# A change to a kernel

A Trainium2 kernel in raw Bass. Each change is traced through the code before it is run; then its result is given, and at the end why.

## The inputs

From the reference program:

~~~python
D_MODEL = 1024
BATCH = 1
SEQ = 512
DEPTH = 1
D_PLE = 256
RWKV_WIDTH = D_MODEL // 2
RWKV_HEAD = 64
RWKV_HEADS = RWKV_WIDTH // RWKV_HEAD
DECAY_LORA = 64
AAA_LORA = 64
GATE_LORA = 128
GN_EPS = RWKV_HEAD * 1e-5
DIFF_WIDTH = D_MODEL // 2
DIFF_HEADS = 4
DIFF_HEAD_DIM = DIFF_WIDTH // DIFF_HEADS // 2
SUBLN_EPS = 1e-5
Q_BLOCK = 128
D_FF = 4 * D_MODEL
NORM_EPS = 1e-6
RWKV_COLS = 3 * RWKV_WIDTH + DECAY_LORA + AAA_LORA + GATE_LORA
ATTN_COLS = 3 * DIFF_WIDTH
GATE_COLS = 2 * D_MODEL
IN_COLS = RWKV_COLS + ATTN_COLS + GATE_COLS
PLE_DIM = 256
EPS = 1e-6
GLA_HEADS = 4
GLA_DK = D_MODEL // 2 // GLA_HEADS
GLA_DV = D_MODEL // GLA_HEADS
GLA_RANK = 16
GLA_TAU = 16.0
GLA_CHUNK = 64
GLA_QK_W = GLA_HEADS * GLA_DK
GLA_V_W = GLA_HEADS * GLA_DV
ATT_GROUPS = ((128, 1), (512, 4), (2048, 16))
ATT_HEADS_PER_GROUP = 4
ATT_HEAD_DIM = 128
N_ATT_GROUPS = len(ATT_GROUPS)
N_ATT_HEADS = N_ATT_GROUPS * ATT_HEADS_PER_GROUP
ATT_W = ATT_HEADS_PER_GROUP * ATT_HEAD_DIM
def setup_inputs(seed=0):
    out = dict(first_inputs(seed))
    for name, value in second_inputs(seed + 1).items():
        if name != "x":
            out[name + "_2"] = value
    return out
def setup_inputs(seed=0):
    import zlib
    import numpy as np
    out = dict(_drawn_inputs(seed))
    spreads = {}
    factors = {'rwkv_w2': 8.0,
     'rwkv_a0': 3.804,
     'rwkv_a2': 4.272,
     'rwkv_k_k': 6.357,
     'rwkv_k_a': 3.326,
     'rwkv_lnx_w': 3.485,
     'rwkv_lnx_b': 8.0,
     'lam_k1': 2.745,
     'lam_k2': 4.305,
     'norm_ple_g': 7.851,
     'ln1_2': 4.016,
     'b_a_2': 3.345,
     'gla_gn_2': 22.068,
     'ln2_2': 12.078,
     'ln3_2': 200.0,
     'ln_f_2': 22.675,
     'p_2': 8.0,
     'w_pp_2': 8.0,
     'w_pg_2': 8.0,
     'rel_bias_2': 6.071}
    for name, (base, spread) in spreads.items():
        noise = np.random.default_rng([zlib.crc32(name.encode()), seed]).standard_normal(out[name].shape)
        drawn = base * np.exp(spread * noise) if base else spread * noise
        out[name] = jnp.asarray(drawn.astype(out[name].dtype))
    for name, factor in factors.items():
        out[name] = (out[name] * factor).astype(out[name].dtype)
    return out
~~~

## The kernel

This version passes the check below. Parts that the changes do not touch are left out, as marked.

~~~python
import math
from contextlib import ExitStack
import numpy as np
import concourse.bass as bass
from concourse import mybir
F32 = mybir.dt.float32
F32R = mybir.dt.float32r
ALU = mybir.AluOpType
ACT = mybir.ActivationFunctionType
AX_X = mybir.AxisListType.X
P = 128
SEQ = 512
TT = SEQ // P
D = 1024
DT = D // P
RW = 512
RT = RW // P
NH = 8
HN = 64
CH = 64
NC = SEQ // CH
FF_T = 4 * D // P
FF_H = FF_T // 2
NRW = 14
RING = 4
BANKS = 8
TOGETHER = 3
LEVELS = (1, 2, 4, 8, 16, 32)
GATES = [(name, m) for m in range(DT) for name in ("ga", "gb")]
GATE_STEPS = (1, 4, 7, 10, 12, 14)
GATE_LEVELS = ((0, 2), (0, 4), (1, 3), (2, 2), (2, 4), (3, 3))
LAG = 2
NORM_EPS = 1e-6
DECAY = math.exp(-0.5)
LAMBDA_INIT = 0.8 - 0.6 * math.exp(0.0)
DILS = (1, 4, 16)
STRIDES = (1, 4, 4)
NEG = -1e30
RELW = 384
NWORK = 49
NSLAB = NWORK + 16 + 4 * RING
VEC = {}
_at = 0
for _name, _n in (("norm_mix_g", 8), ("rwkv_mu", 14), ("rwkv_w0", 4), ("rwkv_a0", 4), ("rwkv_k_k", 4),
                  ("rwkv_k_a", 4), ("rwkv_r_k", 4), ("rwkv_lnx_w", 4), ("rwkv_lnx_b", 4),
                  ("lam_q1", 1), ("lam_k1", 1), ("lam_q2", 1), ("lam_k2", 1), ("diff_subln_g", 1),
                  ("norm_mlp_g", 8), ("norm_ple_g", 8), ("final_norm_g", 8), ("ln1_2", 8),
                  ("b_a_2", 4), ("gla_gn_2", 8), ("ln2_2", 8), ("ln3_2", 8), ("ln_f_2", 8)):
    VEC[_name] = (_at, _n)
    _at += _n
NVEC = _at
CON = {}
# ... lines 53 to 57 left out
NCON = _at
def block_counts():
    return [("rwkv", 14), ("qk0", 2), ("v", 4), ("qk1", 6), ("gates", 16), ("pab", 8), ("out", 8), ("ff1", 16), ("ff2", 16), ("ff1b", 16),
            ("ff2b", 16), ("ple", 2), ("gate", 8),
            ("hk", 4), ("hq", 4), ("hv", 8), ("att0", 12), ("hr", 8), ("att", 24), ("gates2", 8), ("merge2", 20), ("out2", 8),
            ("ff1_2", 16), ("ff2_2", 16), ("ff1b_2", 16), ("ff2b_2", 16), ("ple2", 2), ("gate2", 8)]
def block_starts():
    at, out = 0, {}
    for name, n in block_counts():
        out[name] = at
        at += n
    out["end"] = at
    return out
BS = block_starts()
def job_order():
# ... lines 73 to 106 left out
    for m in range(DT):
        j += [("pa", m), ("pb", m)]
    j += tail_jobs(1)
    j += [("ha",)] + [("hk", i) for i in range(TOGETHER)]
# ... lines 111 to 134 left out
def level_gate(t, n):
    return [GATES[len(GATE_STEPS) + GATE_LEVELS.index((t, n))]] if (t, n) in GATE_LEVELS else []
def late_gates():
    return GATES[len(GATE_STEPS) + len(GATE_LEVELS):]
def group_jobs(g):
    if g == 3:
        return [("gg", i // 2) if i % 2 == 0 else None for i in range(2 * DT)]
    return ([("q2", g, i) for i in range(4)] + [("k2", g, i) for i in range(4)]
            + [("v2", g, e, t) for e in range(2) for t in range(TT)])
def tail_jobs(blk):
# ... lines 145 to 151 left out
    for half in range(2):
        j += [("f1", blk, half, i) for i in range(FF_H)]
        j += [("f2", blk, half, m) for m in range(DT)]
    j += [("pp", blk, m) for m in range(2)] + [("ss", first + 1)] + [("pp", blk, m) for m in range(2, DT)]
    j += [("pg", blk, m) for m in range(DT)] + [("ss", first + 2)]
    if blk == 1:
        j += [("ss", 4)]
    return j
def attention_jobs(units, names, comps, filler):
    s, t, o = names
    j = []
    for i in range(len(units) + LAG + 1):
        if i < len(units):
            j += [(s, *units[i], c) for c in range(comps)]
            j += filler[i]
        if LAG <= i < len(units) + LAG:
            j += [(t, *units[i - LAG])]
        if i > LAG:
            j += [(o, *units[i - LAG - 1])]
    return j
def weight_block(job):
# ... lines 173 to 177 left out
    if name in ("av", "hv"):
        return BS["v"] + 2 * at[0] if name == "av" else BS["hv"] + 4 * at[0] + 2 * at[1]
    if name in ("ga", "gb", "pa", "pb"):
        return (BS["gates"] + 2 * at[0] + "ab".index(name[1])) if name[0] == "g" else BS["pab"] + at[0]
    if name in ("at", "gt", "og"):
        start = BS["merge2"] + 5 * (at[0] // 2)
        return start + {"gt": at[0] % 2, "og": 2 + at[0] % 2, "at": 4}[name]
    if name in ("q2", "k2", "v2"):
        start = BS["att0"] if at[0] == 0 else BS["att"] + 12 * (at[0] - 1)
        return start + {"q2": at[1], "k2": 4 + at[1], "v2": 8 + 2 * at[1]}[name]
    if name in ("wo", "f1", "f2", "pp", "pg"):
        blk = "" if at[0] == 1 else "2"
        if name in ("f1", "f2"):
            start = BS[("ff1" if name == "f1" else "ff2") + ("b" if at[1] else "") + ("_2" if blk else "")]
            return start + at[2] * (1 if name == "f1" else 2)
        return BS[{"wo": "out", "pp": "ple", "pg": "gate"}[name] + blk] + (at[1] // 4 if name == "pp" else at[1])
    return None
def two_blocks(nc, stream, xT, pT, p2T, vecs, cons, dist, w2a2, g2, wha, wa2, relc, reltab, sel, scratch, spill, outT):
# ... lines 196 to 206 left out
    with ctx:
        def sb(name, shape):
            return ctx.enter_context(nc.sbuf_tensor(name, shape, F32))
        named = {}
        def sem(name):
            if name not in named:
                named[name] = ctx.enter_context(nc.semaphore(name))
            return named[name]
# ... lines 215 to 217 left out
        def at_tile(name, tile, shape, dtype=F32):
            return nc.alloc_sbuf_tensor_at(name, shape, dtype, offset=slab_at + tile * SEQ * 4)
        work = at_tile("work", 0, [P, NWORK, SEQ])
# ... lines 221 to 238 left out
        psum = [ctx.enter_context(nc.psum_tensor(f"bank{b}", [P, 512], F32)) for b in range(BANKS)]
# ... lines 240 to 245 left out
        def bank(job):
            return psum[place[job][0]]
        def nth(*job):
            return place[job][0]
        def computed(*job):
            b, use = place[job]
            return bank_full[b], use + 1
        def is_drained(*job):
            b, use = place[job]
            return bank_drained[b], use + 1
        def blocks_to(*job):
            return min(begun[job] + RING, BS["end"])
        def V(name, i=0):
            a = VEC[name][0] + i
            return vec[:, a:a + 1]
        def C(name, i=0):
            a, n = CON[name]
            return con[:, a + i * P:a + i * P + min(n, P)]
        def W(i):
            return work[:, i, :]
        def R(i):
            return work_r[:, i, :]
        OMU, OKA, G08 = 0, 14, 18
        LAMP, LAM, ELAM = 19, 21, 24
        NLAM, EPS = 30, 32
        EPSILONS = (NORM_EPS, 1e-5, HN * 1e-5)
# ... lines 272 to 278 left out
        TMP = 45
        WDAD, GD, TANH = 44, 48, 28
        SGD = w2a2_sb[:, :]
        FEAT = {0: KK0, 1: A0, 2: K0, 3: V0}
        OB = [44, 32, 33, 34]
        GB0 = 20
        Y0, G0 = 0, 39
        YL = 43
        ONES = C("ones")
        def tok(q, t):
            return W(39 + t if q == 3 else 36 + q)
        def shift_slot(i):
            return work[:, TMP:TMP + 3, :].rearrange("p a b -> p (a b)")[:, 513 * (i % 2):513 * (i % 2) + 513]
        def grp(tile):
            return tile.rearrange("p (m n) -> p m n", m=4)
        LT = [W(8), W(9)]
        QBT = [W(10), W(11)]
        MT = [W(TMP), W(TMP + 1)]
        QKT = [W(TMP + 2), W(TMP + 3)]
        TG = [bias[:, 0, :], bias[:, 1, :]]
        TTG = [bias[:, 2, :], bias[:, 3, :]]
        XG = [nr[:, 0, :], nr[:, 1, :]]
        def state_at(c):
            return (A0, 0) if c == 1 else (K0, c - 1)
        HQ0, HK0, E0, KTOK, HV, Z0, OG, CUMB = 0, 4, 8, 12, 16, 24, 28, 32
        STATE, SILU = 8, 16
        GROUP = [[4, 5, 6, 7, 36, 37, 38, 39, 40, 41, 42, 43], [0, 1, 2, 3, 8, 9, 10, 11, 12, 13, 14, 15]]
        OUTG = [[24, 25, 26, 27], [44, 0, 1, 2], [8, 9, 10, 11]]
        LR, HA = 12, 36
        OA_HI, OATT = 4, 24
        MERGED, MERGED_HI = 8, 36
        def aq(g, i):
            return W(GROUP[g % 2][i])
        def probs_tile(i, c):
            return (TMP + 2 * (i % 3) if i % 3 < 2 else GB0 + 6) + c
        def gate_home(job):
            return x[:, job[1], :] if job[0] == "ga" else W(GB0 + job[1])
        def perm(ap, g, n=SEQ):
            if STRIDES[g] == 1:
                return ap
            return ap.rearrange("p (i z) -> p z i", z=TT)
        def classed(ap, g):
            if STRIDES[g] == 1:
                return ap
            return ap.rearrange("p (z i) -> p z i", z=TT)
        units1 = [(hh, b) for hh in range(4) for b in range(TT)]
        units2 = {g: [(g, hh, t) for hh in range(4) for t in range(TT)] for g in range(3)}
        LATE_DMAS = {}
        block = ctx.enter_context(nc.Block())
        @block.sync
        def _(sp):
            def load(slot, index, used=None):
                if used is not None:
                    sp.wait_ge(ring_used, used)
                sp.dma_start(ring[:, slot, :, :].rearrange("p k n -> p (k n)"),
                             stream[index, :, :]).then_inc(ring_full[slot], 16)
            for s in range(RING):
                load(s, s)
            turns = (BS["end"] - RING) // RING
            with sp.Fori(1, turns + 1) as turn:
                for s in range(RING):
                    sp.wait_ge(ring_used, turn * RING + (s - RING + 1))
                    sp.dma_start(ring[:, s, :, :].rearrange("p k n -> p (k n)"),
                                 stream[bass.ds(turn * RING + s, 1), :, :].rearrange("a p n -> p (a n)")
                                 ).then_inc(ring_full[s], 16)
            for n in range(RING * (turns + 1), BS["end"]):
                load(n % RING, n, n - RING + 1)
            for m in range(DT):
                sp.wait_ge(sem("y_out"), m + 1)
                sp.dma_start(outT[m * P:(m + 1) * P, :], hf[:, m, :]).then_inc(sem("stored"), 16)
            sp.wait_ge(sem("stored"), 16 * DT)
        @block.gpsimd
        def _(pool):
            for m in range(DT):
                pool.wait_ge(sem("merged1"), m + 1)
                pool.dma_start(x[:, m, :], xT[m * P:(m + 1) * P, :]).then_inc(sem("x_again"), 16)
                pool.wait_ge(sem("x_again"), 16 * (m + 1))
            pool.wait_ge(*is_drained("wo", 1, DT - 1))
            pool.dma_start(work[:, 35:37, :], pT.rearrange("(k p) t -> p k t", p=P)).then_inc(sem("p_in"), 16)
            pool.dma_start(work[0:33, 32:35, 0:RELW], relc).then_inc(sem("relc_in"), 16)
            pool.dma_start(g2_sb[0:16, :], wa2).then_inc(sem("wa2_in"), 16)
            pool.dma_start(w2a2_sb[0:4, :], sel).then_inc(sem("sel_in"), 16)
            for c in range(12):
                pool.wait_ge(*is_drained("rel", c))
                pool.dma_start(scratch[c, 0:P * RELW].rearrange("(p n) -> p n", n=RELW),
                               work[:, 40 + c % 4, 0:RELW]).then_inc(sem(f"rel_out{c}"), 16)
            for c in range(12):
                g, hh = divmod(c, 4)
                pool.wait_ge(sem(f"rel_out{c}"), 16)
                skew = scratch[c, P - 1:P - 1 + P * (RELW - 1)].rearrange("(p n) -> p n", n=RELW - 1)
                if g == 0:
                    src, dst = skew[:, 0:2 * P], bias[:, hh // 2, 2 * P * (hh % 2):2 * P * (hh % 2 + 1)]
                else:
                    src, dst = skew[:, P:2 * P], bias[:, 1 + g, P * hh:P * (hh + 1)]
                pool.dma_start(dst, src).then_inc(sem(f"bias_in{g}"), 16)
            pool.wait_ge(sem("h4"), DT)
            pool.dma_start(spill.rearrange("(k p) t -> p k t", p=P), x[:, :, :]).then_inc(sem("x_out"), 16)
            pool.wait_ge(sem("x_out"), 16)
            for m in range(DT):
                pool.wait_ge(sem("merged2"), m + 1)
                pool.dma_start(x[:, m, :], spill[m * P:(m + 1) * P, :]).then_inc(sem("x_back"), 16)
                pool.wait_ge(sem("x_back"), 16 * (m + 1))
            pool.wait_ge(*is_drained("wo", 2, DT - 1))
            pool.dma_start(work[:, 35:37, :], p2T.rearrange("(k p) t -> p k t", p=P)).then_inc(sem("p2_in"), 16)
            pool.wait_ge(sem("p2_in"), 16)
        @block.tensor
        def _(pe):
            state = {"next": 0, "release": 0, "used": 0}
            def take(*job):
                assert order[state["next"]] == job, (order[state["next"]], job)
                state["next"] += 1
                b, use = place[job]
                if use:
                    pe.wait_ge(bank_drained[b], use)
                return psum[b]
            def finish(ins, *job):
                return ins.then_inc(bank_full[place[job][0]], 1)
            def have(index):
                pe.wait_ge(sem("split_lo"), index + 1)
            def mm(out, lhsT, rhs, start, stop, last=False):
                ins = pe.matmul(out, lhsT, rhs, start=start, stop=stop, skip_group_check=True)
                if state["release"] and not last:
                    state["release"] -= 1
                    ins.then_inc(ring_used, 1)
                return ins
            def done_with(n):
                state["release"] += n
            def project(job, rhs, k0=0, kn=8):
                index = weight_block(job)
                out = take(*job)
                have(index)
                s = index % RING
                for k in range(kn):
                    xk = rhs(k, 0)
                    mm(out[:, :], ring_hi[:, s, k0 + k, :], xk, k == 0, False)
                    mm(out[:, :], ring_lo[:, s, k0 + k, :], xk, False, False)
                for k in range(kn):
                    ins = mm(out[:, :], ring_hi[:, s, k0 + k, :], rhs(k, 1), False, k == kn - 1, k == kn - 1)
                ins.then_inc(bank_full[nth(*job)], 1)
            def plain(hi, lo):
                return lambda k, part: lo(k) if part else hi(k)
# ... lines 420 to 426 left out
                def tokens(part, k):
                    if stride == 1:
                        return part[:, k, t * P:(t + 1) * P]
                    return part[:, k, :].rearrange("p (i z) -> p z i", z=TT)[:, t, :]
# ... lines 431 to 438 left out
            def squares(n):
                out = take("ss", n)
                pe.wait_ge(sem("sq_added"), (DT - 1) * (n + 1))
                pe.matmul(out[:, :], ONES, nr[:, 1, :], start=True, stop=True,
                          skip_group_check=True).then_inc(bank_full[nth("ss", n)], 1)
# ... lines 444 to 458 left out
            def single(job, pairs, cols=SEQ, parts=P):
                for i, (out, lhsT, rhs, start, stop) in enumerate(pairs):
                    ins = mm(out, lhsT, rhs, start, stop, i == len(pairs) - 1)
                ins.then_inc(bank_full[nth(*job)], 1)
# ... lines 463 to 497 left out
            def scores1(hh, b):
                pe.wait_ge(*is_drained("qk", 2 * hh + 1))
                for c in range(2):
                    r = slice(64 * c, 64 * c + 64)
                    out = take("s", hh, b, c)
                    single(("s", hh, b, c), [(out[:, 0:(b + 1) * P], work[r, Q1 + hh, b * P:(b + 1) * P],
                                              work[r, K1 + hh, 0:(b + 1) * P], True, True)])
            def turn1(i, hh, b):
                pe.wait_ge(sem("attn1"), i + 1)
                out = take("t", hh, b)
                for kt in range(b + 1):
                    ins = pe.transpose(out[:, kt * P:(kt + 1) * P],
                                       W(probs_tile(i, 0))[:, kt * P:(kt + 1) * P], ident)
                ins.then_inc(bank_full[nth("t", hh, b)], 1)
            def values1(i, hh, b):
                pe.wait_ge(*is_drained("t", hh, b))
                out = take("o", hh, b)
                single(("o", hh, b), [(out[:, 0:P], work[:, V1 + kt, hh * P:(hh + 1) * P],
                                       nr[:, i % 2, kt * P:(kt + 1) * P], kt == 0, kt == b)
                                      for kt in range(b + 1)])
# ... lines 518 to 529 left out
            def turn_tile(q, t):
                out = take("tr", q, t)
                for m in range(RT):
                    ins = pe.transpose(out[:, m * P:(m + 1) * P],
                                       work[:, FEAT[q] + m, t * P:(t + 1) * P], ident)
                ins.then_inc(bank_full[nth("tr", q, t)], 1)
# ... lines 536 to 557 left out
            def feat(q0, g, m, t):
                return work[64 * g:64 * g + 64, q0 + m, t * P:(t + 1) * P]
# ... lines 560 to 645 left out
                def cell(q0, g, m, c):
                    return work[64 * g:64 * g + 64, q0 + m, c * CH:(c + 1) * CH]
# ... lines 648 to 687 left out
            for m in range(DT):
                project(("pa", m), plain(lambda k: R(OA_HI + k), lambda k: R(Y0 + k)), 0, 4)
                project(("pb", m), plain(lambda k: R(BO0 + k), lambda k: R(OB[k])), 4, 4)
                done_with(1)
            def rel(c):
                out = take("rel", c)
                single(("rel", c), [(out[:, 0:RELW], tab[0:33, c:c + 1].broadcast_to([33, P]),
                                     work[0:33, 32 + c // 4, 0:RELW], True, True)])
            def tail(blk):
                n0 = 1 if blk == 1 else 5
                for m in range(DT):
                    if m == 0:
# ... lines 700 to 702 left out
                if blk == 1:
                    pe.wait_ge(sem("relc_in"), 16)
                    pe.wait_ge(sem("tab_in"), 16)
                    for c in range(4):
                        rel(c)
                squares(n0)
                if blk == 1:
                    for c in range(4, 12):
                        rel(c)
                for half in range(2):
                    if half == 0:
                        project_together([("f1", blk, 0, i) for i in range(TOGETHER)], n0)
                    for i in range(0 if half else TOGETHER, FF_H):
                        project(("f1", blk, half, i), hk)
# ... lines 717 to 735 left out
                for m in range(DT):
                    project(("pp", blk, m), plain(lambda k: R(37 + k), lambda k: R((39, 44)[k])), 2 * (m % 4), 2)
                    if m % 4 == 3:
                        done_with(1)
                    if m == 1:
                        squares(n0 + 1)
                project_together([("pg", blk, m) for m in range(TOGETHER)], n0 + 1)
                for m in range(TOGETHER, DT):
                    project(("pg", blk, m), hk)
                    done_with(1)
                squares(n0 + 2)
            tail(1)
            squares(4)
# ... lines 749 to 776 left out
            def group_job(g, i):
                if g == 3:
                    if i % 2 == 0:
                        project(("gg", i // 2), hk)
                        done_with(1)
                elif i < 8:
                    project((("q2", "k2")[i // 4], g, i % 4), hk)
                    done_with(1)
                else:
                    project_tokens(("v2", g), i // 4 - 2, i % 4, STRIDES[g])
# ... lines 787 to 793 left out
                def hv(m, rows, a, b):
                    return work[rows, HV + 2 * t + m // 2, 256 * (m % 2) + a:256 * (m % 2) + b]
# ... lines 796 to 830 left out
            def scores2(g, m, t):
                wide = g == 0 and t > 0
                out = take("s2", g, m, t, 0)
                lo = (t - 1 if wide else t) * P
                single(("s2", g, m, t, 0), [(out[:, 0:(2 if wide else 1) * P], aq(g, m)[:, t * P:(t + 1) * P],
                                             aq(g, 4 + m)[:, lo:(t + 1) * P], True, True)])
            def turn2(i, g, m, t):
                pe.wait_ge(sem("attn2"), 16 * g + i + 1)
                out = take("t2", g, m, t)
                for kt in range(2 if g == 0 and t > 0 else 1):
                    ins = pe.transpose(out[:, kt * P:(kt + 1) * P],
                                       W(TMP + i % 4)[:, kt * P:(kt + 1) * P], ident)
                ins.then_inc(bank_full[nth("t2", g, m, t)], 1)
            def values2(i, g, m, t):
                pe.wait_ge(*is_drained("t2", g, m, t))
                kts = [t - 1, t] if g == 0 and t > 0 else [t]
                out = take("o2", g, m, t)
                single(("o2", g, m, t), [(out[:, 0:P], aq(g, 8 + kt)[:, m * P:(m + 1) * P],
                                          nr[:, i % 2, n * P:(n + 1) * P], n == 0, n == len(kts) - 1)
                                         for n, kt in enumerate(kts)])
# ... lines 851 to 890 left out
        def _(act):
# ... lines 892 to 901 left out
            def tick():
                count["step"] += 1
                return 1
            def f(out, in_, func, **kw):
                return nc.scalar.activation(out, in_, func, **kw)
            def split_hi(upto):
                for n in range(count["split"], upto):
                    act.wait_ge(ring_full[n % RING], 16 * (n // RING + 1))
                    f(ring_hi[:, n % RING, :, :], ring[:, n % RING, :, :], ACT.Copy).then_inc(sem("split_hi"), 1)
                count["split"] = max(count["split"], upto)
            def high(n, i):
                act.wait_ge(sem(f"f{n}"), i + 1)
                f(h_hi[:, i, :], W(TMP + i % 4), ACT.Copy).then_inc(sem(f"h{n}"), 1)
            def square(n, i):
                if i >= 4:
                    act.wait_ge(sem("sq_added"), (DT - 1) * n + max(i - 4, 1))
                f(W(TMP + i % 4), x[:, i, :], ACT.Square).then_inc(sem("sq"), 1)
            def inverse_roots(dst, jobs, size, eps, announce):
                for n, job in enumerate(jobs):
                    split_hi(blocks_to(*job))
                    act.wait_ge(*computed(*job))
                    f(dst(n), bank(job)[:, :], ACT.Ln, scale=1.0 / size,
                      bias=vx[:, EPS + eps:EPS + eps + 1]).then_inc(bank_drained[nth(*job)], 1)
                for n, job in enumerate(jobs):
                    act.wait_ge(*is_drained(*job))
                    f(dst(n), dst(n), ACT.Exp, scale=-0.5).then_inc(sem(announce), 1)
            def root(n):
                inverse_roots(lambda i: nr[:, 0, :], [("ss", n)], D, 0, "root")
            def highs(n):
                for i in range(DT):
                    high(n, i)
            def high_part(dst, src, announce):
                f(dst, src, ACT.Copy).then_inc(sem(announce), 1)
# ... lines 935 to 954 left out
            def copy_qk(i):
                split_hi(blocks_to("qk", i))
                act.wait_ge(*computed("qk", i))
                f(W((K1 if i % 2 else Q1) + i // 2), bank(("qk", i))[:, :], ACT.Copy,
                        scale=1.0 if i % 2 else 0.125).then_inc(bank_drained[nth("qk", i)], 1)
# ... lines 960 to 989 left out
                act.wait_ge(sem("before"), m + 1)
# ... lines 991 to 1000 left out
            def probs1(i, hh, b):
                n = (b + 1) * P
                for c in range(2):
                    split_hi(blocks_to("s", hh, b, c))
                    act.wait_ge(sem("negmax1"), 2 * i + c + 1)
                    t = W(probs_tile(i, c))[:, 0:n]
                    s = stat[:, 2 * (i % 3) + c, :]
                    f(t, t, ACT.Exp, bias=s[:, 1:2], accum_out=s[:, 2:3]).then_inc(sem("exp1"), 1)
            def copy_turn(i, *job):
                split_hi(blocks_to(*job))
                act.wait_ge(*computed(*job))
                n = P * (job[-1] + 1) if job[0] == "t" else P * (2 if job[1] == 0 and job[3] > 0 else 1)
                f(nr[:, i % 2, 0:n], bank(job)[:, 0:n], ACT.Copy).then_inc(bank_drained[nth(*job)], 1)
            def copy_out1(i, hh, b):
                split_hi(blocks_to("o", hh, b))
                act.wait_ge(*computed("o", hh, b))
                f(work[:, OB[hh], b * P:(b + 1) * P], bank(("o", hh, b))[:, 0:P], ACT.Copy).then_inc(bank_drained[nth("o", hh, b)], 1)
            def copy_raw(dst, *job):
                split_hi(blocks_to(*job))
                act.wait_ge(*computed(*job))
                f(dst, bank(job)[:, :], ACT.Copy).then_inc(bank_drained[nth(*job)], 1)
# ... lines 1022 to 1034 left out
            def copy_tile(q, t):
                split_hi(blocks_to("tr", q, t))
                act.wait_ge(*computed("tr", q, t))
                f(tok(q, t), bank(("tr", q, t))[:, :], ACT.Copy).then_inc(bank_drained[nth("tr", q, t)], 1)
# ... lines 1039 to 1047 left out
            def gate(job):
                split_hi(blocks_to(*job))
                act.wait_ge(*computed(*job))
                f(gate_home(job), bank(job)[:, :], ACT.Sigmoid).then_inc(bank_drained[nth(*job)], 1)
# ... lines 1052 to 1095 left out
            for m in range(DT):
                split_hi(blocks_to("pb", m))
                act.wait_ge(*is_drained("pb", m))
                act.wait_ge(sem("merged1"), m + 1)
                high_part(R(MERGED_HI + m), W(MERGED + m), "merged_hi1")
            def copy_rel(c):
                split_hi(blocks_to("rel", c))
                act.wait_ge(*computed("rel", c))
                if c >= 4:
                    act.wait_ge(sem(f"rel_out{c - 4}"), 16)
                f(work[:, 40 + c % 4, 0:RELW], bank(("rel", c))[:, 0:RELW], ACT.Copy).then_inc(bank_drained[nth("rel", c)], 1)
            def tail(blk):
                n0 = 1 if blk == 1 else 5
                for m in range(DT):
                    split_hi(blocks_to("wo", blk, m))
                    act.wait_ge(*is_drained("wo", blk, m))
                    square(n0, m)
                if blk == 1:
                    for c in range(4):
                        copy_rel(c)
                root(n0)
                for i in range(DT):
                    high(n0, i)
                    if blk == 1:
                        copy_rel(4 + i)
                act.wait_ge(sem(f"l{n0}"), DT)
                for half in range(2):
                    for i in range(FF_H):
# ... lines 1124 to 1139 left out
                for m in range(DT):
                    split_hi(blocks_to("f2", blk, 1, m))
                    act.wait_ge(*is_drained("f2", blk, 1, m))
                    square(n0 + 1, m)
                root(n0 + 1)
                for m in range(DT):
                    split_hi(blocks_to("pp", blk, m))
                    act.wait_ge(*computed("pp", blk, m))
                    f(W(m), bank(("pp", blk, m))[:, :], ACT.Copy).then_inc(bank_drained[nth("pp", blk, m)], 1)
                    high(n0 + 1, m)
                for m in range(DT):
                    split_hi(blocks_to("pg", blk, m))
# ... lines 1152 to 1155 left out
                    if m:
                        act.wait_ge(sem(f"x3_{blk}"), m)
                        if m == 1:
                            act.wait_ge(sem(f"l{n0 + 1}"), DT)
                        square(n0 + 2, m - 1)
                act.wait_ge(sem(f"x3_{blk}"), DT)
                square(n0 + 2, DT - 1)
                root(n0 + 2)
            tail(1)
            for m in range(DT):
# ... lines 1166 to 1252 left out
            def probs2(i, g, m, t):
                n = P * (2 if g == 0 and t > 0 else 1)
                split_hi(blocks_to("s2", g, m, t, 0))
                act.wait_ge(sem("negmax2"), 16 * g + i + 1)
                s = W(TMP + i % 4)[:, 0:n]
                f(s, s, ACT.Exp, bias=stat[:, 4 + i % 4, 1:2],
                       accum_out=lse[:, g, 1, 4 * m + t:4 * m + t + 1]).then_inc(sem("exp2"), 1)
            def copy_out2(i, g, m, t):
                split_hi(blocks_to("o2", g, m, t))
                act.wait_ge(*computed("o2", g, m, t))
                src = bank(("o2", g, m, t))[:, 0:P]
                if STRIDES[g] == 1:
                    dst = W(OUTG[g][m])[:, t * P:(t + 1) * P]
                else:
                    dst = W(OUTG[g][m]).rearrange("p (i z) -> p z i", z=TT)[:, t, :]
                f(dst, src, ACT.Copy).then_inc(bank_drained[nth("o2", g, m, t)], 1)
# ... lines 1269 to 1283 left out
            def gate_tile(m):
                split_hi(blocks_to("gt", m))
                act.wait_ge(*computed("gt", m))
                f(W(TMP + m % 2), bank(("gt", m))[:, :], ACT.Sigmoid).then_inc(bank_drained[nth("gt", m)], 1)
            def high_merged(m):
                split_hi(blocks_to("at", m))
                act.wait_ge(*is_drained("og", m))
                act.wait_ge(sem("merged2"), m + 1)
                high_part(R(MERGED_HI + m), W(MERGED + m), "merged_hi2")
            gate_tile(0)
            gate_tile(1)
            for m in range(DT):
                f(x[:, m, :], x[:, m, :], ACT.Sigmoid).then_inc(sem("sig_gg"), 1)
            for m in range(4):
                split_hi(blocks_to("wb", m, 2))
                act.wait_ge(*is_drained("wb", m, 2))
                act.wait_ge(sem("oatt"), m + 1)
                high_part(R(OA_HI + m), W(OATT + m), "oatt_hi")
            for m in range(DT):
                high_merged(m)
                if m < DT - 2:
                    gate_tile(m + 2)
            tail(2)
        @block.vector
        def _(dve):
            count = {"step": 0, "split": 0}
            v = nc.vector
            def tick():
                count["step"] += 1
                return 1
            def split_lo(upto):
                for n in range(count["split"], upto):
                    dve.wait_ge(sem("split_hi"), n + 1)
                    v.tensor_tensor(ring_lo[:, n % RING, :, :], ring[:, n % RING, :, :], ring_hi[:, n % RING, :, :],
                                    ALU.subtract).then_inc(sem("split_lo"), 1)
                count["split"] = max(count["split"], upto)
            def low_part(dst, src, high, announce):
                v.tensor_tensor(dst, src, high, ALU.subtract).then_inc(sem(announce), 1)
            def add_square(n, i):
                if i:
                    dve.wait_ge(sem("sq"), DT * n + i + 1)
                    if i > 1:
                        dve.wait_ge(sem("sq_added"), (DT - 1) * n + i - 1)
                    v.tensor_tensor(nr[:, 1, :], W(TMP) if i == 1 else nr[:, 1, :], W(TMP + i % 4),
                                    ALU.add).then_inc(sem("sq_added"), 1)
            def scale_of(n):
                split_lo(blocks_to("ss", n))
                dve.wait_ge(sem("root"), n + 1)
            def normed(n, gain, dest, announce):
                scale_of(n)
                for i in range(DT):
                    v.scalar_tensor_tensor(out=dest(i), in0=x[:, i, :], scalar=V(gain, i), in1=nr[:, 0, :],
                                           op0=ALU.mult, op1=ALU.mult).then_inc(sem(announce), 1)
                    if i and n == 3:
                        add_square(4, i - 1)
                if n == 3:
                    add_square(4, DT - 1)
            def norm(n, gain):
                scale_of(n)
                for i in range(DT + 1):
                    if i < DT:
                        if i >= 4:
                            dve.wait_ge(sem(f"h{n}"), i - 3)
                            dve.wait_ge(sem(f"l{n}"), i - 3)
                        v.scalar_tensor_tensor(out=W(TMP + i % 4), in0=x[:, i, :], scalar=V(gain, i), in1=nr[:, 0, :],
                                               op0=ALU.mult, op1=ALU.mult).then_inc(sem(f"f{n}"), 1)
                    if i == 4 and n == 4:
                        split_lo(blocks_to("ha"))
                        dve.wait_ge(*computed("ha"))
                        v.tensor_tensor(work[0:16, HA, :], bank(("ha",))[0:16, :], nr[0:16, 0, :],
                                        ALU.mult).then_inc(bank_drained[nth("ha")], 1)
                    if i:
                        dve.wait_ge(sem(f"h{n}"), i)
                        low_part(h_lo[:, i - 1, :], W(TMP + (i - 1) % 4), h_hi[:, i - 1, :], f"l{n}")
            xt = lambda i: x[:, i, :]
            for i, value in enumerate(EPSILONS):
                v.memset(vx[:, EPS + i:EPS + i + 1], value).then_inc(sem("lamp"), 1)
            dve.wait_ge(sem("vec_in"), 16)
            for e in range(2):
                v.tensor_tensor(vx[:, LAMP + e:LAMP + e + 1], V(f"lam_q{e + 1}"), V(f"lam_k{e + 1}"), ALU.mult).then_inc(sem("lamp"), 1)
            a = VEC["rwkv_mu"][0]
            v.tensor_scalar(vx[:, OMU:OMU + 14], vec[:, a:a + 14], -1.0, 1.0, ALU.mult, ALU.add).then_inc(dve_step, tick())
            a = VEC["rwkv_k_a"][0]
            v.tensor_scalar(vx[:, OKA:OKA + 4], vec[:, a:a + 4], -1.0, 1.0, ALU.mult, ALU.add).then_inc(dve_step, tick())
            v.tensor_scalar(vx[:, G08:G08 + 1], V("diff_subln_g"), 1.0 - LAMBDA_INIT, None, ALU.mult).then_inc(dve_step, tick())
            v.memset(keep[:, :], 1.0).then_inc(dve_step, tick())
            dve.wait_ge(dve_step, count["step"])
            v.memset(keep[:, :].rearrange("p (c n) -> p c n", n=CH)[:, :, 0:1], 0.0).then_inc(dve_step, tick())
            for i in range(1, DT):
                add_square(0, i)
            dve.wait_ge(sem("dist_in"), 16)
            for hh in range(4):
                v.tensor_scalar(bias[:, hh, :], W(16), -2.0 ** (-8.0 * (hh + 1) / 4), None, ALU.mult).then_inc(dve_step, tick())
            split_lo(blocks_to("lam"))
            dve.wait_ge(*is_drained("lam"))
            v.tensor_tensor(vx[:, LAM:LAM + 1], vx[:, ELAM:ELAM + 1], vx[:, ELAM + 1:ELAM + 2], ALU.subtract).then_inc(dve_step, tick())
            dve.wait_ge(dve_step, count["step"])
            v.tensor_scalar(vx[:, NLAM:NLAM + 1], vx[:, LAM:LAM + 1], -1.0, -LAMBDA_INIT, ALU.mult, ALU.add).then_inc(dve_step, tick())
            norm(0, "norm_mix_g")
            dve.wait_ge(sem("l0"), DT)
            dve.wait_ge(sem("wha_in"), 16)
            for k in range(DT):
                v.tensor_scalar(wha_sb[:, k, :], wha_sb[:, k, :], V("ln1_2", k), None, ALU.mult).then_inc(sem("wha_g"), 1)
            for i in range(2):
                v.memset(shift_slot(i)[:, 0:1], 0.0).then_inc(sem("shift_zero"), 1)
            dve.wait_ge(dve_step, count["step"])
            homes = [R0, R0 + 1, R0 + 2, R0 + 3, K0, K0 + 1, K0 + 2, K0 + 3, V0, V0 + 1, V0 + 2, V0 + 3, WDAD, GD]
            for i in range(NRW):
                split_lo(blocks_to("rw", i))
                dve.wait_ge(sem("mu_part"), i + 1)
                if i < 2:
                    dve.wait_ge(sem("shift_zero"), 2)
                v.scalar_tensor_tensor(out=W(homes[i]), in0=bank(("rw", i))[:, :], scalar=vx[:, OMU + i:OMU + i + 1],
                                             in1=shift_slot(i)[:, 0:512], op0=ALU.mult, op1=ALU.add).then_inc(bank_drained[nth("rw", i)], 1)
# ... lines 1398 to 1402 left out
                v.tensor_tensor(W(SIG0 + m), W(CUM0 + m), W(SIG0 + m), ALU.subtract).then_inc(sem("before"), 1)
# ... lines 1404 to 1458 left out
            def mix1(i, hh, b):
                n = (b + 1) * P
                t0, t1 = (W(probs_tile(i, c))[:, 0:n] for c in range(2))
                s0, s1 = (stat[:, 2 * (i % 3) + c, :] for c in range(2))
                dve.wait_ge(sem("exp1"), 2 * i + 2)
                v.reciprocal(s0[:, 3:4], s0[:, 2:3]).then_inc(dve_step, tick())
                v.reciprocal(s1[:, 3:4], s1[:, 2:3]).then_inc(dve_step, tick())
                dve.wait_ge(dve_step, count["step"])
                v.tensor_scalar(t0, t0, s0[:, 3:4], None, ALU.mult).then_inc(dve_step, tick())
                v.tensor_scalar(s1[:, 4:5], s1[:, 3:4], vx[:, NLAM:NLAM + 1], None, ALU.mult).then_inc(dve_step, tick())
                dve.wait_ge(dve_step, count["step"])
                v.scalar_tensor_tensor(out=t0, in0=t1, scalar=s1[:, 4:5], in1=t0, op0=ALU.mult, op1=ALU.add).then_inc(sem("attn1"), 1)
# ... lines 1471 to 1481 left out
            def heads(c):
                return c.unsqueeze(1).broadcast_to([P, 4, P])
            def cells(q0, g, c):
                return work[64 * g:64 * g + 64, q0:q0 + 4, c * CH:(c + 1) * CH]
# ... lines 1486 to 1588 left out
            def merge(blk, m, a, gate_a, b, gate_b, temp):
                split_lo(blocks_to(a, m))
                dve.wait_ge(*computed(a, m))
                v.tensor_tensor(temp[m % 2], bank((a, m))[:, :], gate_a, ALU.mult).then_inc(bank_drained[nth(a, m)], 1)
                split_lo(blocks_to(b, m))
                dve.wait_ge(*computed(b, m))
                v.tensor_tensor(temp[2 + m % 2], bank((b, m))[:, :], gate_b, ALU.mult).then_inc(bank_drained[nth(b, m)], 1)
                split_lo(blocks_to(a, m))
                dve.wait_ge(*is_drained(a, m))
                split_lo(blocks_to(b, m))
                dve.wait_ge(*is_drained(b, m))
                v.tensor_tensor(W(MERGED + m), temp[m % 2], temp[2 + m % 2], ALU.add).then_inc(sem(f"merged{blk}"), 1)
            def low_merged(blk, m):
                dve.wait_ge(sem(f"merged_hi{blk}"), m + 1)
                low_part(R(MERGED + m), W(MERGED + m), R(MERGED_HI + m), f"merged_lo{blk}")
            dve.wait_ge(sem("gates"), len(GATE_STEPS))
            for job in GATES[len(GATE_STEPS):]:
                split_lo(blocks_to(*job))
                dve.wait_ge(*is_drained(*job))
            for m in range(DT):
                if m >= 2:
                    dve.wait_ge(sem("merged1"), m - 1)
                merge(1, m, "pa", x[:, m, :], "pb", W(GB0 + m), [hf[:, i, :] for i in range(4)])
                if m:
                    low_merged(1, m - 1)
            low_merged(1, DT - 1)
            def tail(blk):
                n0 = 1 if blk == 1 else 5
                for m in range(DT):
                    dve.wait_ge(sem("x_again" if blk == 1 else "x_back"), 16 * (m + 1))
                    split_lo(blocks_to("wo", blk, m))
                    dve.wait_ge(*computed("wo", blk, m))
                    v.tensor_tensor(xt(m), bank(("wo", blk, m))[:, :], xt(m), ALU.add).then_inc(bank_drained[nth("wo", blk, m)], 1)
                    if m:
                        add_square(n0, m - 1)
                add_square(n0, DT - 1)
                split_lo(blocks_to("wo", blk, DT - 1))
                dve.wait_ge(*is_drained("wo", blk, DT - 1))
                norm(n0, "norm_mlp_g" if blk == 1 else "ln2_2")
                dve.wait_ge(sem(f"l{n0}"), DT)
                for half in range(2):
                    for i in range(FF_H + 1):
                        n = FF_H * half + i
                        if i < FF_H:
                            split_lo(blocks_to("f1", blk, half, i))
                            dve.wait_ge(*is_drained("f1", blk, half, i))
                            v.tensor_tensor(W(TMP + i % 4), W(TMP + i % 4), W(TMP + i % 4), ALU.mult).then_inc(sem(f"hid{blk}"), 1)
                        if i:
                            dve.wait_ge(sem(f"hid_hi{blk}"), n)
                            low_part(R(FF_H + i - 1), W(TMP + (i - 1) % 4), R(i - 1), f"hid_lo{blk}")
                    if half == 0:
                        for k in range(2):
                            dve.wait_ge(sem("p_hi"), 2 * (blk - 1) + k + 1)
                            low_part(R((39, 44)[k]), W(35 + k), R(37 + k), "p_lo")
                    for m in range(DT):
                        split_lo(blocks_to("f2", blk, half, m))
                        dve.wait_ge(*computed("f2", blk, half, m))
                        if half:
                            split_lo(blocks_to("f2", blk, 0, m))
                            dve.wait_ge(*is_drained("f2", blk, 0, m))
                        v.tensor_tensor(xt(m), bank(("f2", blk, half, m))[:, :], xt(m), ALU.add).then_inc(bank_drained[nth("f2", blk, half, m)], 1)
                        if half and m:
                            add_square(n0 + 1, m - 1)
                add_square(n0 + 1, DT - 1)
                split_lo(blocks_to("f2", blk, 1, DT - 1))
                dve.wait_ge(*is_drained("f2", blk, 1, DT - 1))
                norm(n0 + 1, "norm_ple_g" if blk == 1 else "ln3_2")
                for m in range(DT):
                    split_lo(blocks_to("pg", blk, m))
                    dve.wait_ge(*is_drained("pg", blk, m))
                    split_lo(blocks_to("pp", blk, m))
                    dve.wait_ge(*is_drained("pp", blk, m))
                    v.tensor_tensor(W(m), W(m), W(8 + m % 4), ALU.mult).then_inc(dve_step, tick())
                    dve.wait_ge(dve_step, count["step"])
                    v.tensor_tensor(xt(m), xt(m), W(m), ALU.add).then_inc(sem(f"x3_{blk}"), 1)
                    if m:
                        add_square(n0 + 2, m - 1)
                add_square(n0 + 2, DT - 1)
            tail(1)
            normed(3, "final_norm_g", xt, "h3")
            split_lo(blocks_to("ss", 3))
            dve.wait_ge(sem("h3"), DT)
            norm(4, "ln1_2")
            for m in range(RT):
                split_lo(blocks_to("z", m))
                dve.wait_ge(*computed("z", m))
                v.tensor_scalar(W(Z0 + m), bank(("z", m))[:, :], V("b_a_2", m), None, ALU.add).then_inc(bank_drained[nth("z", m)], 1)
            for m in range(RT):
                dve.wait_ge(sem("ln"), m + 1)
                v.scalar_tensor_tensor(out=W(Z0 + m), in0=W(Z0 + m), scalar=0.0, in1=W(CUMB + m),
                                                  op0=ALU.min, op1=ALU.subtract).then_inc(dve_step, tick())
                dve.wait_ge(dve_step, count["step"])
                v.tensor_tensor_scan(W(CUMB + m), keep[:, :], W(Z0 + m), 0.0, ALU.mult, ALU.add).then_inc(sem("cum2"), 1)
            dc = pc
            chunks = lambda tile: tile.rearrange("p (c n) -> p c n", n=CH)
            for m in range(RT):
                split_lo(blocks_to("hq", 3))
                dve.wait_ge(sem("e_inv"), m + 1)
                v.tensor_copy(dc[:, m, :], chunks(W(E0 + m))[:, :, CH - 1]).then_inc(dve_step, tick())
                split_lo(blocks_to("hq", m))
                dve.wait_ge(*is_drained("hq", m))
                v.tensor_tensor(W(HQ0 + m), W(HQ0 + m), W(E0 + m), ALU.mult).then_inc(sem("gla_q"), 1)
                split_lo(blocks_to("hk", m))
                dve.wait_ge(*is_drained("hk", m))
                v.tensor_tensor(W(Z0 + m), W(Z0 + m), W(HK0 + m), ALU.mult).then_inc(sem("gla_k"), 1)
                v.tensor_copy(ends[:, m, :], chunks(W(CUMB + m))[:, :, CH - 1]).then_inc(dve_step, tick())
                dve.wait_ge(dve_step, count["step"])
                v.tensor_tensor(chunks(W(CUMB + m)), ends[:, m, :].unsqueeze(2).broadcast_to([P, NC, CH]),
                                     chunks(W(CUMB + m)), ALU.subtract).then_inc(sem("to_end"), 1)
            for m in range(RT):
                split_lo(blocks_to("hv", 1, 1, TT - 1))
                dve.wait_ge(sem("e_end"), m + 1)
                v.tensor_tensor(W(HK0 + m), W(HK0 + m), W(CUMB + m), ALU.mult).then_inc(sem("kout"), 1)
            dve.wait_ge(sem("gla_q"), 4)
            for m in range(4):
                v.memset(W(STATE + m // 2)[:, 256 * (m % 2):256 * (m % 2) + 256], 0.0).then_inc(sem("gstate"), 1)
            dve.wait_ge(dve_step, count["step"])
            def gla_update(c):
                for hh in range(2):
                    split_lo(blocks_to("up", c, hh))
# ... lines 1709 to 1770 left out
            def scale2(i, g, m, t):
                n = P * (2 if g == 0 and t > 0 else 1)
                s = W(TMP + i % 4)[:, 0:n]
                st = stat[:, 4 + i % 4, :]
                dve.wait_ge(sem("exp2"), 16 * g + i + 1)
                v.reciprocal(st[:, 3:4], lse[:, g, 1, 4 * m + t:4 * m + t + 1]).then_inc(dve_step, tick())
                dve.wait_ge(dve_step, count["step"])
                v.tensor_scalar(s, s, st[:, 3:4], None, ALU.mult).then_inc(sem("attn2"), 1)
# ... lines 1779 to 1841 left out
def shape_constants():
# ... lines 1843 to 1845 left out
    def put(name, a, k=0):
        at = CON[name][0] + k * P
        con[:, at:at + a.shape[1]] = a
# ... lines 1849 to 1859 left out
    dist = np.where(d >= 0, d, -NEG).astype(np.float32)
    delta = 255 - np.arange(RELW)
    relc = np.zeros((33, 3, RELW), np.float32)
    for g, dil in enumerate(DILS):
        stride = STRIDES[g]
# ... lines 1865 to 1868 left out
        bucket = np.where(n < 16, n, np.minimum(large, 31)).astype(np.int32)
        for m in range(RELW):
            if band[m]:
                relc[bucket[m], g, m] = 1.0
        relc[32, g, :] = np.where(band, 0.0, NEG)
    sel = np.zeros((4, 4 * P), np.float32)
    for k in range(4):
        sel[k, k * P:(k + 1) * P] = 1.0
    return con, dist, relc, sel
def column_blocks(w, n=P):
    k, cols = w.shape
    return w.reshape(k // P, P, cols // n, n).transpose(2, 1, 0, 3).reshape(cols // n, P, k // P * n)
def long_blocks(w):
    k, cols = w.shape
    return (w.reshape(k // D, 8, P, cols // P, P).transpose(3, 0, 2, 1, 4).reshape(cols // P * (k // D), P, D))
# ... lines 1884 to 1891 left out
    def halves(up, down):
        up = column_blocks(up)
        down = long_blocks(down).reshape(DT, 4, P, D)
        out = []
        for h in range(2):
            out += [up[FF_H * h:FF_H * (h + 1)], down[:, 2 * h:2 * h + 2].reshape(2 * DT, P, D)]
        return out
    def four(w):
        return column_blocks(w).reshape(2, 4, P, 2 * P).transpose(0, 2, 1, 3).reshape(2, P, D)
# ... lines 1901 to 1918 left out
def packed_vectors(a):
    out = np.zeros((P, NVEC), np.float32)
    for name, (at, n) in VEC.items():
        vals = a[name].reshape(-1)
        if vals.size < P:
            out[0:vals.size, at] = vals
        else:
            out[:, at:at + n] = vals.reshape(n, P).T
    return out
def kernel(**inputs):
    import concourse.bacc as bacc
    from concourse.bass_utils import run_bass_kernel_spmd as run
    a = {k: np.asarray(v) for k, v in inputs.items()}
    con, dist, relc, sel = shape_constants()
    w_ha = a["w_in_2"][0][:, 3072:3088].reshape(8, P, 16).transpose(1, 0, 2)
    arrays = {
# ... lines 1935 to 1944 left out
        "wa2": a["w_a2_2"][0],
        "relc": relc,
        "reltab": np.concatenate([a["rel_bias_2"], np.ones((1, 12), np.float32)], 0),
        "sel": sel,
# ... lines 1949 to 1951 left out
    args = [nc.dram_tensor(k, v.shape, mybir.dt.from_np(v.dtype), kind="ExternalInput").ap() for k, v in arrays.items()]
    scratch = nc.dram_tensor("scratch", (12, P * RELW + P), F32, kind="Internal").ap()
    spill = nc.dram_tensor("spill", (D, SEQ), F32, kind="Internal").ap()
    outT = nc.dram_tensor("outT", (D, SEQ), F32, kind="ExternalOutput").ap()
# ... lines 1956 to 1959 left out
~~~

## The check

Each version is built for the chip and then run in the instruction-level simulator with its race detector on. The run must end, and the outputs must be finite and agree with the reference within bounds. A version can fail by a data race, a semaphore race, a deadlock, NaN or inf, wrong values, a read of memory that it has not written, or a refusal by the build. The simulator fills memory that was never written with NaN and refuses most reads of bytes that still belong to an earlier tile. The race detector takes semaphore waits and drains, with what follows from them, as order. Queue order serves between TensorE's matmuls and transposes, except in the row-tile case below; on another engine it does not order a compute instruction's write after an earlier compute instruction's read, whatever the distance. It also counts as data races, when nothing orders them, two engines on one PSUM bank and 32-partition quadrant, reads included; two matmuls from different row tiles of one tiling mode into one bank and quadrant; and two Pool instructions in which different Q7 cores both read or both write the same 16 partitions, the cores being counted from each operand's start partition. A wait on an engine's compute instruction covers its earlier compute instructions. Most reads of SBUF or PSUM bytes last written under another tensor's name are refused, padding included.

## Change 1, to the kernel above

~~~diff
--- before.py
+++ after.py
@@ -353,9 +353,10 @@
                 pool.wait_ge(sem("merged1"), m + 1)
                 pool.dma_start(x[:, m, :], xT[m * P:(m + 1) * P, :]).then_inc(sem("x_again"), 16)
                 pool.wait_ge(sem("x_again"), 16 * (m + 1))
+            pool.wait_ge(*is_drained("pb", DT - 1))
+            pool.dma_start(work[0:33, 32:35, 0:RELW], relc).then_inc(sem("relc_in"), 16)
             pool.wait_ge(*is_drained("wo", 1, DT - 1))
             pool.dma_start(work[:, 35:37, :], pT.rearrange("(k p) t -> p k t", p=P)).then_inc(sem("p_in"), 16)
-            pool.dma_start(work[0:33, 32:35, 0:RELW], relc).then_inc(sem("relc_in"), 16)
             pool.dma_start(g2_sb[0:16, :], wa2).then_inc(sem("wa2_in"), 16)
             pool.dma_start(w2a2_sb[0:4, :], sel).then_inc(sem("sel_in"), 16)
             for c in range(12):
@@ -1338,9 +1339,11 @@
                         add_square(4, i - 1)
                 if n == 3:
                     add_square(4, DT - 1)
-            def norm(n, gain):
+            def norm(n, gain, blocks=0):
                 scale_of(n)
                 for i in range(DT + 1):
+                    if i == 5:
+                        split_lo(blocks)
                     if i < DT:
                         if i >= 4:
                             dve.wait_ge(sem(f"h{n}"), i - 3)
@@ -1652,7 +1655,7 @@
                 add_square(n0 + 1, DT - 1)
                 split_lo(blocks_to("f2", blk, 1, DT - 1))
                 dve.wait_ge(*is_drained("f2", blk, 1, DT - 1))
-                norm(n0 + 1, "norm_ple_g" if blk == 1 else "ln3_2")
+                norm(n0 + 1, "norm_ple_g" if blk == 1 else "ln3_2", blocks_to("pp", blk, DT - 1))
                 for m in range(DT):
                     split_lo(blocks_to("pg", blk, m))
                     dve.wait_ge(*is_drained("pg", blk, m))
~~~

### Trace

1. The diff, hunk by hunk.
   - Pool queue: the `relc` load into `work[0:33, 32:35, 0:RELW]` moves ahead of the `wo` 7 wait and p load, behind a new wait on `is_drained("pb", 7)`. It touches tiles 32 to 34 and `relc_in`.
   - `norm` gains `blocks=0`, and at `i == 5` runs `split_lo(blocks)`. This touches `ring_lo`, `split_hi`, `split_lo`.
   - The `norm(n0 + 1, ...)` call passes `blocks_to("pp", blk, DT - 1)`.

2. Who last uses tiles 32 to 34 before the moved load? `OB = [44, 32, 33, 34]`, and `project(("pb", m), plain(lambda k: R(BO0 + k), lambda k: R(OB[k])), 4, 4)` reads them as low parts for m = 0 to 7. The last matmul of pb 7 increments `bank_full`. The vector engine waits `computed(b, m)`, multiplies and increments `bank_drained`, and the pool wait follows that. The Trainium skill states that matmuls start and complete in program order, so all pb reads precede the load. The low parts had to be complete before pb could use them, so earlier reads and writes of these tiles lie behind the same chain.

3. Does anything touch 32 to 34 between pb 7 and the old place? The output projection works from MERGED 8 to 15 and MERGED_HI 36 to 43. `merge` uses `hf` temps, x and GB0 20 to 27; its sums go to 8 to 15. TMP is 45 to 48. The p load takes 35 and 36, and 36 is a MERGED_HI tile, but that load still stands after the `wo` 7 wait. Feed-forward tiles are `R(i - 1)`, 0 to 15, and `R(FF_H + i - 1)`, 16 to 31. None meets 32 to 34 in the printed lines; some lines of `tail` are left out.

4. Can the new wait hang or be met by a foreign increment? Before it, the pool has waited `merged1` up to 8. The eighth merge sum is issued only after `dve.wait_ge(*is_drained(b, m))` with m = 7, so the value is already there. The count never falls, and each later use of a bank waits in `take` for its drain. PE still waits `relc_in` at 16, from one load, before `rel` reads `work[0:33, 32 + c // 4, 0:RELW]`; the bytes are written under `work` and read under `work`.

5. Default `blocks=0`: `range(count["split"], 0)` is empty, and the `max` keeps the count. Norms 0, 1, 4 and 5 are unchanged.

6. Norm 2 (blk 1) and norm 6 (blk 2): can `split_lo` at i = 5 wait for a split that needs a later f? `weight_block` gives pp `at[1] // 4`, so pp 0 to 3 use block q and pp 4 to 7 use q+1. With `begun` as the block index (its definition is left out), pp 4 and pp 7 both give q+5, so the newest block is q+4. ScalarE reaches `split_hi(blocks_to("pp", blk, 4))` after `high(n0 + 1, 3)`, which needs f = 4. At i = 5 the vector engine has already issued f 0 to 4, so f reaches 5. No cycle there.

7. What must block q+4 have? Sync waits `ring_used` n-3 = q+1. Block q is released by `done_with(1)` after pp 3, on the first matmul of pp 4. That needs `have(q+1)`, and `scale_of` already split to `blocks_to("ss", n0 + 1)`, where `ss` lies between pp 1 and pp 2, hence to q+4 exclusive. Bank reuse: placement is left out, but ScalarE copies pp 0 to 3 with f no higher than 4, and `root` drains `ss`. So pp 4 starts without f 5 or later, and q+4 arrives.

8. Would a larger `begun` for pp 7 break this? A bound needing q+1 itself released would also stop ScalarE at its own `split_hi` ahead of `computed("pp", ...)`, whose block PE has yet to finish. The index reading therefore stands.

9. Is the earlier `ring_lo` write into slot q % 4 safe? The chain is pp 4's first matmul, `ring_used`, load, `ring_full`, `split_hi`, then the subtract. All reads of block q complete before it. The subtract touches only ring tensors, so its neighbours at i = 4 and 5 share no bytes with it. Later `split_lo` calls skip the finished blocks.

10. Weighing: the load's order is closed by pb 7's drain. The riskiest new access is the mid-norm split; it is closed by f having reached 5 while ScalarE needs only 4 to produce q+4. The residue is the hidden `begun` and `place`. The forecast is a pass.

Verdict before the run: it passes the check (chance of passing: 90 in 100).

### Result

The version passed the check.

## Why change 1 passed

A near version deadlocked:

~~~text
DeadlockException: Deadlock detected!
simulate(): machine quiescent with 20 timeline(s) still parked — deadlock:
  core 0 I-12534: parked on SemWait { wait: SyncWait { sync_type: semaphore, id: 228, ant_name: Some("f2"), wait_mode: sem_ge_imm, wait_value: Some(4), wait_reg: None }, receive_overhead_ns: 8 }
  core 0 I-15735: parked on SemWait { wait: SyncWait { sync_type: semaphore, id: 204, ant_name: Some("split_hi"), wait_mode: sem_ge_imm, wait_value: Some(127), wait_reg: None }, receive_overhead_ns: 7 }
[cut]
~~~

From that version to this one:

~~~diff
--- before.py
+++ after.py
@@ -354,7 +354,8 @@
                 pool.dma_start(x[:, m, :], xT[m * P:(m + 1) * P, :]).then_inc(sem("x_again"), 16)
                 pool.wait_ge(sem("x_again"), 16 * (m + 1))
+            pool.wait_ge(*is_drained("pb", DT - 1))
+            pool.dma_start(work[0:33, 32:35, 0:RELW], relc).then_inc(sem("relc_in"), 16)
             pool.wait_ge(*is_drained("wo", 1, DT - 1))
             pool.dma_start(work[:, 35:37, :], pT.rearrange("(k p) t -> p k t", p=P)).then_inc(sem("p_in"), 16)
-            pool.dma_start(work[0:33, 32:35, 0:RELW], relc).then_inc(sem("relc_in"), 16)
             pool.dma_start(g2_sb[0:16, :], wa2).then_inc(sem("wa2_in"), 16)
             pool.dma_start(w2a2_sb[0:4, :], sel).then_inc(sem("sel_in"), 16)
@@ -1342,5 +1343,5 @@
                 scale_of(n)
                 for i in range(DT + 1):
-                    if i == 3:
+                    if i == 5:
                         split_lo(blocks)
                     if i < DT:
~~~

The easiest place to break is `split_lo(blocks)` inside `norm`. VectorE waits there for ScalarE, while ScalarE's `high` waits for VectorE's `f` increments.

By `block_counts`, "ple" holds blocks 122 and 123, so pp 4 to 7 use block 123. With `begun + RING` that gives a bound of 127, whose newest block is 126 and whose wait is `split_hi` at 127. ScalarE reaches that split only at pp 4, after `high(n0 + 1, 3)`, which waits `f2` at 4.

With `if i == 3:`, VectorE stops before its fourth scaling, so `f2` stands at 3. The message prints both halves: one wait on `f2` for 4 and one on `split_hi` for 127, likely ScalarE's and VectorE's. Each needs the other.

With `if i == 5:`, `f2` has reached 5. The low part at i = 4 has also waited `h2` at 4, so `high(2, 3)` is already complete. ScalarE can go on to pp 4, TensorE's first matmul there can release block 122, and block 126 can arrive.

The rule comes from the code and the message: an in-order queue must not wait for a split that sits behind its own later increment.

The trace in hindsight. The forecast was right. Step 6 decided it: `high(n0 + 1, 3)` needs f at 4, the hook has f at 5, and the newest block is q+4, which is 126 for q = 122. Steps 6 and 8 assumed that `begun` is the block index; the message's 127 equals 123 + RING and agrees with that for the first block, though a larger bound would have parked at the same wait. Step 7 rested on bank placement that is left out, and step 3 on the printed part of `tail`; the pass settles both for the simulated run. A pass says nothing of the chip.

To carry over. When a weight-split call is moved into the middle of a loop that feeds another engine, count the increments already issued at that point against what the other engine needs before it can produce the newest block awaited.
